# A change to a kernel

A Trainium2 kernel in Tile for eight cores. Each change is traced through the code before it is run; then its result is given, and at the end why.

## The inputs

From the reference program:

~~~python
D_MODEL = 1024
BATCH = 1
SEQ = 512
DEPTH = 2
GRID_W = 64
CTX_LEN = 256
D_MIX = D_MODEL
HEAD_DIM = 64
D_ATT = D_MIX // 4
D_RWKV = D_MIX // 4
D_POOL = D_MIX // 4
D_FOUR = D_MIX - D_ATT - D_RWKV - D_POOL
N_Q_HEADS = D_ATT // HEAD_DIM
N_KV_HEADS = 2
D_KV = N_KV_HEADS * HEAD_DIM
N_RWKV_HEADS = D_RWKV // HEAD_DIM
POOL_WINDOWS = (2, 4, 8, 16)
N_POOL_GROUPS = 4
POOL_GROUP = D_POOL // N_POOL_GROUPS
N_FOUR_GROUPS = 4
FOUR_GROUP = D_FOUR // N_FOUR_GROUPS
DECAY_RANK = 32
ICL_RANK = 32
GATE_RANK = 64
D_FF = 2816
Q_BLOCK = 128
ROPE_THETA = 10000.0
LN_EPS = 1e-5
QK_EPS = 1e-6
GN_EPS = 64e-5
N_SUB = 3
DEEPNORM_ALPHA = (2 * DEPTH) ** 0.25
DEEPNORM_BETA = (8 * DEPTH) ** -0.25
SPLIT_SIZES = (D_ATT, D_KV, D_KV, D_RWKV, D_RWKV, D_RWKV, D_RWKV, D_POOL, D_FOUR)
D_IN = D_ATT + 2 * D_KV + 4 * D_RWKV + D_POOL + D_FOUR
kernel_name = "hybrid_headgroup_dit_block"
F32 = jnp.float32
~~~

The reference program's inputs, by name, type and shape, before any split over the cores:

~~~text
x: bfloat16 [1, 512, 1024]
c: bfloat16 [1, 1024]
ctx: bfloat16 [1, 256, 1024]
c_ctx: bfloat16 [1024]
w_mod: bfloat16 [2, 1024, 9216]
b_mod: bfloat16 [2, 9216]
ln_g: bfloat16 [2, 3, 1024]
ln_b: bfloat16 [2, 3, 1024]
w_ffn_in: bfloat16 [2, 2, 1024, 5632]
w_ffn_out: bfloat16 [2, 2, 2816, 1024]
w_in: bfloat16 [2, 1024, 2048]
q_norm_g: bfloat16 [2, 64]
k_norm_g: bfloat16 [2, 64]
rwkv_mu: bfloat16 [2, 6, 256]
decay_w0: bfloat16 [2, 2, 256]
decay_w1: bfloat16 [2, 2, 256, 32]
decay_w2: bfloat16 [2, 2, 32, 256]
icl_a0: bfloat16 [2, 2, 256]
icl_a1: bfloat16 [2, 2, 256, 32]
icl_a2: bfloat16 [2, 2, 32, 256]
gate_g1: bfloat16 [2, 256, 64]
gate_g2: bfloat16 [2, 64, 256]
k_k: bfloat16 [2, 256]
k_a: bfloat16 [2, 256]
r_k: bfloat16 [2, 4, 64]
gn_g: bfloat16 [2, 256]
gn_b: bfloat16 [2, 256]
pool_w: bfloat16 [2, 4, 64, 64]
pool_scale: bfloat16 [2, 256]
fourier_w: bfloat16 [2, 256, 256]
w_out: bfloat16 [2, 1024, 1024]
~~~

## The kernel

This version passes the check below. Parts that the changes do not touch are left out, as marked.

~~~python
import math
import numpy as np
import concourse.bass as bass
from concourse import mybir
F32, F16, BF, I32 = mybir.dt.float32, mybir.dt.float16, mybir.dt.bfloat16, mybir.dt.int32
A, O, AX_X = mybir.ActivationFunctionType, mybir.AluOpType, mybir.AxisListType.X
G8 = [list(range(8))]
ALL, HEAD = ("core_a", "core_b", "hbm"), ("core_a", "core_b")
ALPHA = 4.0 ** 0.25
CDEC = -math.exp(-0.5)
YS = 1.0 / 64
PSB = {"F": 2, "D": 2, "Q": 2, "A": 2}
# ... lines 13 to 30 left out
def _host_tables():
# ... lines 32 to 58 left out
    for d in range(2):
        st, ic = (strict, incl) if d == 0 else (strict.T, incl.T)
        mg.append(np.block([[st, ic], [st, ic]]))
        lv = []
# ... lines 63 to 77 left out
def kernel(tc, ins, outs):
    nc = tc.nc
    V, S, T, GP, SP = nc.vector, nc.scalar, nc.tensor, nc.gpsimd, nc.sync
# ... lines 81 to 88 left out
    with es:
# ... lines 90 to 95 left out
        def ps(shape, dt=F32, tag="Q"):
            n = 1
            for q in shape[1:]:
                n *= q
            full = pp.tile([128, 512 if dt == F32 else 1024], dt, tag="ps" + tag, name="ps" + tag, bufs=PSB[tag])
            v = full[0:shape[0], 0:n]
            if len(shape) == 3:
                v = v.rearrange("p (a b) -> p a b", a=shape[1])
            elif len(shape) == 4:
                v = v.rearrange("p (a b c) -> p a b c", a=shape[1], b=shape[2])
            return v
# ... lines 107 to 132 left out
            def t(self, shape, dt, name, at=None):
                n = 4 if dt == F32 else 2
                for q in shape[1:]:
                    n *= q
                n = (n + 31) // 32 * 32
                if at is None:
                    at = self.off
                    self.off += n
                    assert self.off <= self.base + self.size, (name, self.off - self.base)
                self.pos[name] = at
                uid[0] += 1
                nm = f"{name}_{uid[0]}"
                return ov.tile(shape, dt, name=nm, tag=nm, offset=at)
        RA = Arena(0, 64 * 1024)
        AA = Arena(64 * 1024, 39 * 1024)
        def bc(ap, axis, n):
            sh = list(ap.shape)
            sh.insert(axis, n)
            return ap.unsqueeze(axis).broadcast_to(sh)
        def gather(dst, src, pat="R p f -> S p R f"):
            with tc.collective(replica_groups=G8, shared_outs=[dst], sems=1) as cc:
                (rs,) = cc.sems
                inc = cc.remote_dma_broadcast_einops(dst, src, remote_sem=rs, repeat=pat)
                cc.wait_inc(rs, inc, acquire=[dst])
        def a2a(dst, src):
            with tc.collective(replica_groups=G8, shared_outs=[dst], sems=1) as cc:
                (rs,) = cc.sems
                inc = cc.remote_dma_broadcast_einops(dst, src, remote_sem=rs, rearrange="R p S f -> S p R f")
                cc.wait_inc(rs, inc, acquire=[dst])
        def after(x, y):
            tc.add_manual_dep(x.ins, y.ins.name, mybir.DependencyInfo(mybir.DependencyClass.NoSync, mybir.DependencyReason.DATA), reason="act table")
        eye = ct([128, 128], F16, "eye")
# ... lines 165 to 198 left out
        cs = slice(0, 64)
        S.dma_start(out=crow[0:8, :], in_=ins["c"][0, :].rearrange("(k p) -> k p", p=128))
        S.dma_start(out=crow[8:16, :], in_=ins["c_ctx"][:].rearrange("(k p) -> k p", p=128))
        GP.dma_start(out=eye[:], in_=cd["eye"][:, :])
        SP.dma_start(out=bm0[0:3, :], in_=bm_src(0, 0))
        wm_load(0, 0, [(RA.t([128, 8, 384], BF, "wm00"), 0, 8)], True)
        S.dma_start(out=xin[0:32, :], in_=ins["ctx"][0, :, :])
        SP.dma_start(out=xin[32:64, :], in_=ins["x"][0, bass.ds(pid * 32, 32), :])
        SP.dma_start(out=xin[64:96, :], in_=ins["x"][0, bass.ds(pid * 32 + 256, 32), :])
        GP.dma_start(out=pra[0:48, :], in_=ins["ln_g"][:, :, :].rearrange("l s (k p) -> (l s k) p", p=128))
        GP.dma_start(out=pra[48:96, :], in_=ins["ln_b"][:, :, :].rearrange("l s (k p) -> (l s k) p", p=128))
        GP.dma_start(out=prb[6:8, cs], in_=ins["decay_w0"][:, 0, :])
        GP.dma_start(out=prb[8:10, cs], in_=ins["icl_a0"][:, 0, :])
        GP.dma_start(out=prb[10:12, cs], in_=ins["k_k"][:, :])
        GP.dma_start(out=prb[12:14, cs], in_=ins["k_a"][:, :])
        GP.dma_start(out=prb[14:16, cs], in_=ins["r_k"][:, 0, :])
        GP.dma_start(out=prb[16:18, cs], in_=ins["pool_scale"][:, :])
        GP.dma_start(out=prb[18:22, :], in_=ins["gn_g"][:, :].rearrange("l (k p) -> (l k) p", p=128))
        GP.dma_start(out=prb[22:26, :], in_=ins["gn_b"][:, :].rearrange("l (k p) -> (l k) p", p=128))
# ... lines 218 to 282 left out
        def run(g):
            for _ in g:
                pass
# ... lines 286 to 301 left out
        def send_h(h, st):
            dst = ap_.tile([128, 8, 8, 32], F16, name="hT" + st, tag="hT" + st, bufs=1)
# ... lines 304 to 330 left out
        def post2(r, p, l, j, st, nxt):
# ... lines 332 to 341 left out
            if nxt is not None:
                gg, bb, _ = mods[nxt[0]]
# ... lines 344 to 357 left out
        def ffn_run(jobs, hooks={}, tail=(), fin=None, fill=(), pre={}):
            AA.reset()
            fb = [{"sl": [AA.t([128, 256], F32, "silu") for _ in range(2)], "act": AA.t([128, 3, 256], F16, "act"),
                   "snd": AA.t([128, 8, 8, 32], F16, "snd"), "rcv": AA.t([128, 8, 8, 32], F16, "rcv")} for _ in range(2)]
            def gu(i, m):
                l, j, st, _ = jobs[i]
# ... lines 364 to 370 left out
                sl = bu["sl"][m % 2]
                S.activation(sl[0:mw, :], pg[0:mw, 0, :], A.Silu)
                V.tensor_tensor(bu["act"][0:mw, m, :], sl[0:mw, :], pg[0:mw, 1, :], O.mult)
            def dn(i):
                l, j, st, _ = jobs[i]
                wd, bu, ga = wdn[l, j], fb[i % 2], mods[l][2]
                for k in range(8):
                    if k % 2 == 0:
                        py = ps([128, 2, 8, 32], tag="D")
# ... lines 380 to 388 left out
            def psum_(i):
                l, j, st, _ = jobs[i]
# ... lines 391 to 527 left out
        def mixer(l, last, nxt):
# ... lines 529 to 534 left out
            st8 = lambda t: t.rearrange("p (s t) -> p s t", s=8)
            st4 = lambda t: t.rearrange("p (s t) -> p s t", s=4)
            H0, H1 = slice(0, 64), slice(64, 128)
            hrow = lambda hf: slice(64 * hf, 64 * hf + 64)
            f3 = lambda t: t.rearrange("p c k -> p (c k)")
            class K:
                pass
            KD = {}
            for kind, nc_, tg in (("c", 2, "D"), ("l", 4, "F")):
                o = K()
                o.n, o.N, o.tg, o.kind = nc_, 64 * nc_, tg, kind
                N = o.N
                o.zA = RA.t([128, 3, N], F16, "zA" + kind)
                o.zB = RA.t([128, 3, N + 2], F16, "zB" + kind)
                o.p2p = RA.t([128, 2 * N + 2], F16, "p2p" + kind)
                KD[kind] = o
            kc, kl = KD["c"], KD["l"]
            pj = {}
            def setup():
                V.memset(kc.zB[H0, :, 0:1], 0.0)
                V.memset(kc.zB[H1, :, 129:130], 0.0)
                V.memset(kl.zB[H0, :, 0:1], 0.0)
                V.memset(kl.zB[H1, :, 257:258], 0.0)
                for o in (kc, kl):
                    V.memset(o.p2p[:, 0:1], 0.0)
                    V.memset(o.p2p[:, 2 * o.N + 1:2 * o.N + 2], 0.0)
            def proj(st):
                hh = hT[st]
                o = kc if st == "c" else kl
                wf = d["wf"]
                if st != "b":
                    pj[o.kind] = ps([128, 2 * o.N])
                o2 = 257 if st == "b" else 1
                p = pj[o.kind][:, o2 - 1:o2 + 255]
                for k in range(8):
                    T.matmul(p, wf[:, k, 0:128], hh[:, k, :], start=k == 0, stop=k == 7)
                yield
                p = ps([128, 256], tag="F")
                for k in range(8):
                    T.matmul(p, wf[:, k, 128:256], hh[:, k, :], start=k == 0, stop=k == 7)
                S.copy(o.p2p[:, o2:o2 + 256], p)
                yield
                for co, cw, units in ((320, 128, (0, 1)), (448, 64, (2,))):
                    p = ps([128, 256], tag="F")
                    for k in range(8):
                        T.matmul(p[0:cw, :], W_[:, k, co:co + cw], hh[:, k, :], start=k == 0, stop=k == 7)
                    for i, u in enumerate(units):
                        rows = hrow(i)
                        s0, s1 = sc[rows, u:u + 1], sc[rows, 3 + u:4 + u]
                        if st == "c":
                            S.activation(o.zA[H0, u, :], p[rows, 0:128], A.Copy, scale=s0)
                            S.activation(o.zA[H1, u, :], p[rows, 128:256], A.Copy, scale=s0)
                            V.tensor_scalar(o.zB[H0, u, 1:130], p[rows, 0:129], s1, None, O.mult)
                            V.tensor_scalar(o.zB[H1, u, 0:129], p[rows, 127:256], s1, None, O.mult)
                        else:
                            hr = H0 if st == "a" else H1
                            S.activation(o.zA[hr, u, :], p[rows, :], A.Copy, scale=s0)
                            if st == "a":
                                S.activation(o.zB[hr, u, 1:257], p[rows, :], A.Copy, scale=s1)
                            else:
                                V.tensor_scalar(o.zB[hr, u, 1:257], p[rows, :], s1, None, O.mult)
                    yield
                if st == "b":
                    V.tensor_copy(kl.zB[H1, :, 0:1], kl.zB[H0, :, 256:257])
                    V.tensor_copy(kl.zB[H0, :, 257:258], kl.zB[H1, :, 1:2])
            at = {}
            def projt_alloc():
                AA.reset()
                at["sendA"] = AA.t([128, 8, 96], F16, "sendA")
                at["sendB"] = AA.t([64, 8, 96], F16, "sendB")
# ... lines 605 to 609 left out
                at["at0"] = AA.off
# ... lines 611 to 617 left out
            def projt(st):
                hh = hT[st]
                i0 = {"a": 0, "b": 2, "c": 4}[st]
                qk, vpf = at["qk"], at["vpf"]
                for i in (i0, i0 + 1):
                    p = ps([128, 320], tag="A")
                    for k in range(8):
                        T.matmul(p, hh[:, k, 128 * (i % 2):128 * (i % 2) + 128], W_[:, k, 0:320], start=k == 0, stop=k == 7)
                    V.tensor_copy(qk[:, i, :], p[:, 0:128])
                    S.copy(vpf[:, i, :], p[:, 128:320])
                    yield
            def qkprep(st):
                i0 = {"a": 0, "b": 2, "c": 4}[st]
                r = slice(2 * i0, 2 * i0 + 4)
                qk = at["qk"][:].rearrange("p i (q c) -> p (i q) c", q=2)[:, r]
                t1, t2, ss = at["qt1"][:, r], at["qt2"][:, r], at["ss"]
                GP.tensor_tensor(t2, qk, qk, O.mult)
                yield
                V.tensor_reduce(ss[:, 0, r], t2, AX_X, O.add)
                yield
                GP.tensor_tensor(t1, qk, d["gc"][:].rearrange("p i q c -> p (i q) c")[:, r], O.mult)
                sw = lambda a, e: a.rearrange("p a (i e) -> p a i e", e=2)[:, :, :, e]
                gs12 = d["gs"][:].rearrange("p i q c -> p (i q) c")[:, r]
                for e in range(2):
                    GP.tensor_tensor(sw(t2, e), sw(qk, 1 - e), sw(gs12, e), O.mult)
                GP.tensor_tensor(t1, t1, t2, O.add)
                S.activation(ss[:, 1, r], ss[:, 0, r], A.Ln, scale=1.0 / 64, bias=eps_t[:, 1:2])
                S.activation(ss[:, 1, r], ss[:, 1, r], A.Exp, scale=-0.5)
                yield
                V.tensor_tensor(at["qk16"][:, r], t1, bc(ss[:, 1, r], 2, 64), O.mult)
                yield
# ... lines 649 to 654 stand in the diff
                N, n, tg, kn = o.N, o.n, o.tg, o.kind
                E = lambda nm, dt=F32: RA.t([128, N], dt, nm + kn)
                cn = lambda t: t.rearrange("p (c t) -> p c t", c=n)
                o.cn = cn
                s2 = RA.t([128, 2 * N], F16, "s2" + kn)
                V.tensor_tensor(s2[:], o.p2p[:, 0:2 * N], o.p2p[:, 2:2 * N + 2], O.add)
                hid = RA.t([128, 2 * N], F16, "hid" + kn)
                V.tensor_tensor(hid[:], pj[kn], s2[:], O.add)
                yield
                o.th = th = RA.t([128, 2 * N], F16, "th" + kn)
                th_(S.activation(th[:], hid[:], A.Tanh, scale=sc[:, 12:13]))
                zs = RA.t([128, 3, N], F16, "zs" + kn)
                o.rkv = rkv = RA.t([128, 3, N], F16, "rkv" + kn)
                V.tensor_tensor(zs[:], o.zB[:, :, 0:N], o.zB[:, :, 2:N + 2], O.add)
                V.tensor_tensor(rkv[:], zs[:], o.zA[:], O.add)
# ... lines 670 to 672 left out
                pw_, pa_ = ps([128, N], tag=tg), ps([128, N], tag=tg)
                for hf in range(2):
                    T.matmul(pw_[hrow(hf), :], w2[0:32, :], th[0:32, N * hf:N * hf + N], start=True, stop=True)
                for hf in range(2):
                    T.matmul(pa_[hrow(hf), :], w2[32:64, :], hid[32:64, N * hf:N * hf + N], start=True, stop=True)
                yield
                lw = E("lw")
                th_(S.activation(lw[:], pw_, A.Tanh, bias=sc[:, 6:7], scale=0.5))
                V.tensor_scalar(lw[:], lw[:], 0.5 * CDEC, 0.5 * CDEC, O.mult, O.add)
                ta = E("ta")
                o.lasttanh = th_(S.activation(ta[:], pa_, A.Tanh, bias=sc[:, 7:8], scale=0.5))
                fk = E("fk")
                S.activation(fk[:], ta[:], A.Identity, scale=sc[:, 9:10], bias=sc[:, 10:11])
                ksq = E("ksq", BF)
                S.activation(ksq[:], k_, A.Square, scale=sc[:, 8:9])
                p = ps([128, N], tag=tg)
# ... lines 689 to 694 left out
                Fc = E("Fc")
                V.tensor_tensor_scan(Fc[:], smask[:, 0:n, :].rearrange("p c t -> p (c t)"), lw[:], 0.0, O.mult, O.add)
                o.tth = tth = RA.t([128, n], F32, "tth" + kn)
                V.tensor_scalar(tth[:], cn(Fc[:])[:, :, 63], 0.5, None, O.mult)
                o.q1 = q1 = E("q1")
                V.tensor_tensor(cn(q1[:]), cn(Fc[:]), bc(tth[:], 2, 64), O.subtract)
                yield
                o.X, o.Y = E("X"), E("Yq")
                V.scalar_tensor_tensor(o.X[:], lw[:], scal[:, 4:5], q1[:], O.mult, O.add)
                V.scalar_tensor_tensor(o.Y[:], lw[:], scal[:, 5:6], q1[:], O.mult, O.add)
                o.kd = kd = E("kd", F16)
                V.tensor_tensor(kd[:], k_, fk[:], O.mult)
                o.lw, o.ta, o.fk = lw, ta, fk
                o.aa = aa = E("aa", F16)
                V.tensor_scalar(aa[:], ta[:], 0.5, 0.5, O.mult, O.add)
            def gatebonus(o):
                kn, N = o.kind, o.N
                sendC = at["sendC"]
                if kn == "c" and last:
                    V.memset(sendC[0:64, :, :, 64:96], 0.0)
                    return
# ... lines 716 to 723 stand in the diff
                    S.mul(sendC[0:64, :, 1, 64:96], st8(p[0:64]), 0.5)
# ... lines 725 to 733 stand in the diff
                    else:
                        V.tensor_tensor(sendC[0:64, 4 * hf:4 * hf + 4, 0, 64:96], st4(p[hrow(hf), :]), st4(v_[hrow(hf), :]), O.mult)
                yield
            def gram(o):
                N, n, tg, kn, cn = o.N, o.n, o.tg, o.kind, o.cn
                r_, k_, v_ = o.rkv[:, 0, :], o.rkv[:, 1, :], o.rkv[:, 2, :]
                E = lambda nm, dt=F32: RA.t([128, N], dt, nm + kn)
                rn = o.rn
                ex(S.activation(rn[:], rn[:], A.Ln, scale=float(2 ** 20)))
                ex(S.activation(rn[:], rn[:], A.Exp, scale=-0.5, bias=eps_t[:, 3:4]))
                Em, Ex, Ep = o.lw, o.ta, o.fk
                ex(S.activation(Em[:], o.X[:], A.Exp, scale=scal[:, 6:7]))
                ex(S.activation(Ex[:], o.Y[:], A.Exp, scale=sg))
                ex(S.activation(Ep[:], o.X[:], A.Exp, scale=sg))
# ... lines 748 to 750 left out
                ex(S.activation(et[:], o.tth[:], A.Exp, scale=2.0))
# ... lines 752 to 757 left out
                o.BKf = BKf = RA.t([128, n, 2, 64], F32, "BKf" + kn)
                V.tensor_tensor(BKf[:, :, 0, :], cn(bv[:]), cn(Em[:]), O.mult)
                V.scalar_tensor_tensor(AR[:, :, 0, :], cn(kk[:]), -1.0, cn(Ex[:]), O.mult, O.mult)
                pl, plt = ps([128, n, 64], tag=tg), ps([128, n, 64], tag=tg)
                for hf in range(2):
                    for c in range(n):
                        T.matmul(plt[hrow(hf), c, :], BKf[hrow(hf), c, 0, :], AR[hrow(hf), c, 0, :], start=True, stop=True)
                for hf in range(2):
                    for c in range(n):
                        T.matmul(pl[hrow(hf), c, :], AR[hrow(hf), c, 0, :], BKf[hrow(hf), c, 0, :], start=True, stop=True)
                yield
                V.tensor_tensor(BKf[:, :, 1, :], cn(o.kd[:]), cn(Em[:]), O.mult)
                V.tensor_tensor(AR[:, :, 1, :], cn(r_), cn(Ep[:]), O.mult)
                o.LT = LT = RA.t([128, n, 64], F16, "LT" + kn)
                V.tensor_tensor(LT[:], plt, bc(maskl[:, 7, :], 1, n), O.mult)
                o.LM = [None] + [RA.t([128, n, 64], F16, f"LM{lv}" + kn) for lv in range(1, 6)]
                nq = n // 2
                o.TB = [[RA.t([128, 2, 2, 64], F16, f"TB{q}" + kn) for q in range(nq)] for _ in range(2)]
                V.tensor_tensor(o.LM[1][:], LT[:], bc(maskl[:, 1, :], 1, n), O.mult)
                for q in range(nq):
                    t0 = o.TB[0][q]
                    cs = slice(2 * q, 2 * q + 2)
                    V.tensor_tensor(t0[:, 0], pl[:, cs, :], bc(maskl[:, 6, :], 1, 2), O.mult)
                    V.tensor_tensor(t0[:, 1], LT[:, cs, :], bc(maskl[:, 0, :], 1, 2), O.mult)
                    tv = t0[:].rearrange("p a c k -> p (a c) k")
                    V.tensor_tensor(tv, tv, bc(eye2[:], 1, 4), O.add)
                yield
                PM = V if kn == "c" else GP
                for lv in range(2, 6):
                    (V if lv == 2 else PM).tensor_tensor(o.LM[lv][:], LT[:], bc(maskl[:, lv, :], 1, n), O.mult)
# ... lines 788 to 790 left out
                o.GM = RA.t([128, 2 * n, 128], F16, "GM" + kn)
# ... lines 792 to 794 left out
                o.UVf = o.UV[:].rearrange("p h c k -> p (h c) k")
                o.BKtf = o.BKt[:].rearrange("p h c k -> p (h c) k")
                o.AXf = o.AX[:].rearrange("p h c a k -> p (h c) (a k)")
                o.et = et
            def gram2(o):
                n, tg, kn, cn = o.n, o.tg, o.kind, o.cn
                eh, AR, BKf, AV, BK16, R0, GM, BKt, AX, UV = o.eh, o.AR, o.BKf, o.AV, o.BK16, o.R0, o.GM, o.BKt, o.AX, o.UV
                PM = V if kn == "c" else GP
                S.mul(AV[:, :, 1, :], cn(o.rkv[:, 2, :]), YS)
                PM.tensor_tensor(AV[:, :, 0, :], AR[:, :, 0, :], bc(eh[:], 2, 64), O.mult)
# ... lines 805 to 823 stand in the diff
                yield
# ... lines 825 to 836 stand in the diff
                nq = n // 2
# ... lines 838 to 843 stand in the diff
                        for c in range(2):
# ... lines 845 to 852 stand in the diff
                        for w in ((1,) if lv == 5 else (0, 1)):
                            for c in range(2):
                                for hf in range(2):
                                    rows = hrow(hf)
                                    if w:
# ... lines 858 to 907 stand in the diff
                n, kn = o.n, o.kind
# ... lines 909 to 952 stand in the diff
                if kind == "c" and last:
                    V.memset(sendA[:, :, 64:96], 0.0)
                    V.memset(at["sendC"][64:128, :, 0, 64:96], 0.0)
                    return
                for w in range(2):
# ... lines 958 to 970 stand in the diff
                        S.activation(ov, iv, A.Copy, scale=sc[64:128, 11:12])
                    else:
                        S.copy(ov, iv)
                    yield
            def att_alloc():
                at["qT"] = AA.t([64, 384], F16, "qT")
                at["atb"] = {nm: [AA.t(sh, dt, nm) for _ in range(2)] for nm, sh, dt in (("mx", [128, 2], F32), ("nm", [128, 1], F32), ("ssum", [128, 2], F32), ("pe", [128, 768], F16), ("rs", [128, 1], F32), ("pT", [128, 6, 128], F16))}
            def attend(j):
                sendA, vpf, qT, kT, atb = at["sendA"], at["vpf"], at["qT"], at["kT"], at["atb"]
                qkv = at["qk16"][:].rearrange("p (i q) c -> p i q c", q=2)
                ta_, tb_ = (j, j + 2) if j < 2 else (4, 5)
                p = ps([128, 128], tag="A")
# ... lines 983 to 988 stand in the diff
                mx, nm, ssum, pe, rs, pT = [atb[x][j % 2] for x in ("mx", "nm", "ssum", "pe", "rs", "pT")]
                pss = []
# ... lines 991 to 999 stand in the diff
                    V.tensor_scalar(nm[:], mx[:, 0:1], -1.0, None, O.mult)
                for i, (c0, W) in enumerate(parts):
                    ex(S.activation(pe[:, c0:c0 + W], pss[i], A.Exp, bias=nm[:], accum_out=ssum[:, i:i + 1]))
                yield
                if len(parts) == 2:
                    V.tensor_tensor(rs[:], ssum[:, 0:1], ssum[:, 1:2], O.add)
                    V.reciprocal(rs[:], rs[:])
                else:
                    V.reciprocal(rs[:], ssum[:, 0:1])
                k0 = parts[0][0]
                V.tensor_scalar(pe[:, k0:768], pe[:, k0:768], rs[:], None, O.mult)
                yield
                p = ps([128, 6, 128], F16, tag="A")
# ... lines 1013 to 1023 stand in the diff
                    S.activation(sendA[0:64, 4 * j:4 * j + 4, 32:64], ov, A.Copy, scale=d1[0:64])
                else:
                    S.activation(sendA[0:64, 0:4, 64:96], ov, A.Copy, scale=d0[0:64])
                    S.activation(sendA[0:64, 4:8, 64:96], ov, A.Copy, scale=d1[0:64])
                yield
            def weave(main, fills, lead=0):
                fills = list(fills)
                def step():
                    while fills:
                        try:
                            next(fills[0])
# ... lines 1035 to 1037 left out
                for _ in range(lead):
                    step()
                for _ in main:
                    step()
                return fills
            def seq(*gens):
                for g in gens:
                    yield from g
            def call(f, *a):
                f(*a)
                return
                yield
            fk, tb = {}, {"tanh": None, "pre": None, "ex": []}
            def ex(x):
                return x
            def th_(x):
                if tb["tanh"] is not None:
                    after(x, tb["tanh"])
                return x
            def begin():
                setup()
                run(proj("c"))
            def mid1():
                fk["c"] = feat(kc)
                projt_alloc()
                next(fk["c"])
                run(projt("c"))
            def lanes(main, gens, w=1):
                gens = list(gens)
                for _ in main:
                    for _ in range(w):
                        for g in list(gens):
                            if next(g, 1) == 1:
                                gens.remove(g)
                return gens
            def expset():
                S.preload_act_table_set("natural_log_exp_and_others")
            def mid2():
# ... lines 1076 to 1119 stand in the diff
                a2a(at["rcA"][:], at["sendA"][:])
            def sendb():
                a2a(at["rcB"][:], at["sendB"][:])
            def post():
                sendA, sendB, sendC, rcA, rcB, rcC = [at[x] for x in ("sendA", "sendB", "sendC", "rcA", "rcB", "rcC")]
                AA.off = at["at0"]
                wa, wr, wF, w4 = wout[l]
                fA = AA.t([128, 4, 96], F16, "fA")
# ... lines 1128 to 1136 left out
                V.tensor_tensor(fF[64:128], pa(rcC[64:128, :, 0, :])[:, :, 0, :], pa(rcC[64:128, :, 0, :])[:, :, 1, :], O.add)
                pc = rcC[0:64].rearrange("p (m h e) a t -> p m h e (a t)", m=2, h=2)
                for h in range(2):
                    V.tensor_tensor(bg[hrow(h)].rearrange("p m a t -> p m (a t)"), pc[:, :, h, 0, :], pc[:, :, h, 1, :], O.add)
                V.tensor_tensor(bg[:, :, 0, :], bg[:, :, 0, :], bc(PB[:, 22 + 2 * l:24 + 2 * l], 2, 96), O.add)
                V.tensor_tensor(fA[:], pa(rcA[:])[:, :, 0, :], pa(rcA[:])[:, :, 1, :], O.add)
# ... lines 1143 to 1146 left out
                S.copy(fF2[:], pF)
                po2 = [ps([128, 4, 96], tag="F") for _ in range(2)]
                def outp(ph):
                    for m in range(8):
                        ms = slice(128 * m, 128 * m + 128)
                        ops = ([(wa[:, h, ms], fA[:, h, :]) for h in range(4)], [(wF[:, h, ms], fF2[:, h, :]) for h in range(2)], [(wr[:, h, ms], fB[:, h, :]) for h in range(2)])[ph]
                        for i, (w_, x_) in enumerate(ops):
# ... lines 1154 to 1157 left out
                for h in range(2):
                    V.tensor_tensor(y[hrow(h)], py_[0:64, :, h, 0, :], py_[0:64, :, h, 1, :], O.add)
                f2 = lambda t: t.rearrange("p h t -> p (h t)")
                S.activation(ysq[:], f2(y[:]), A.Square)
                pm = ps([128, 192], tag="D")
                pe2 = ps([128, 192], tag="D")
                T.matmul(pm, onesg[:], f2(y[:]), start=True, stop=True)
                T.matmul(pe2, onesgb[:], ysq[:], start=True, stop=True)
                S.activation(gv[:, 0], pm, A.Square)
                V.tensor_tensor(f2(yn[:]), f2(y[:]), pm, O.subtract)
                V.tensor_tensor(gv[:, 1], pe2, gv[:, 0], O.subtract)
                V.tensor_scalar(gv[:, 1], gv[:, 1], 0.0, None, O.max)
                ex(S.activation(gv[:, 0], gv[:, 1], A.Ln, bias=eps_t[:, 2:3]))
                ex(S.activation(gv[:, 0], gv[:, 0], A.Exp, scale=-0.5))
                V.tensor_tensor(yn[:], yn[:], bc(PB[:, 18 + 2 * l:20 + 2 * l], 2, 96), O.mult)
                V.tensor_tensor(f2(yn[:]), f2(yn[:]), gv[:, 0], O.mult)
                V.tensor_tensor(yn[:], yn[:], bg[:, :, 0, :], O.add)
                V.tensor_tensor(fB[:], yn[:], bg[:, :, 1, :], O.mult)
                outp(2)
                with tc.manual_schedule(engines={mybir.EngineType.DVE, mybir.EngineType.Pool}):
                    sts = ("a", "b") if last else GR
                    pr = {}
                    def p1(st):
                        o = {"a": 0, "b": 32, "c": 64}[st]
                        r, rs = post1([(po2[mh][:, :, o:o + 32], slice(4 * mh, 4 * mh + 4)) for mh in range(2)], l, 1, st, False)
                        pr[st] = (r, stats(rs))
                    p1(sts[0])
                    for i, st in enumerate(sts):
                        if i + 1 < len(sts):
                            p1(sts[i + 1])
                        post2(*pr[st], l, 1, st, nxt)
                    if not last:
# ... lines 1190 to 1197 left out
        SP.dma_start(out=prb[0:3, cs], in_=ins["rwkv_mu"][0, 0:3, bass.ds(hd * 64, 64)])
        SP.dma_start(out=prb[3:6, cs], in_=ins["rwkv_mu"][1, 0:3, bass.ds(hd * 64, 64)])
        scal = ct([128, 8], F32, "scal")
        SP.dma_start(out=scal[:], in_=cd["scal"][bass.ds(pid, 1), :].broadcast_to([128, 8]))
        d0, d1, sg = scal[:, 0:1], scal[:, 1:2], scal[:, 2:3]
# ... lines 1203 to 1210 left out
        with tc.manual_schedule(engines=MAN):
            V.tensor_copy(eyeb[:], eye[:])
# ... lines 1213 to 1221 left out
            run(modulation(0, 0, 1, bmT[:]))
# ... lines 1223 to 1226 left out
            for i, nm in enumerate(GR):
# ... lines 1228 to 1232 left out
            for st in GR:
                gg, bb, _ = mods[0]
                u0 = wt([128, 8, 32], F32, "u", 2)
                h0 = RA.t([128, 8, 32], F16, "h0" + st)
                V.tensor_tensor(u0[:], xs[st][:], bc(gg[:, SI[st], 0, :], 2, 32), O.mult)
# ... lines 1238 to 1241 left out
            with tc.collective(replica_groups=G8, shared_outs=[hd_[st][:] for st in GR], sems=3) as cc:
                incs = [cc.remote_dma_broadcast_einops(hd_[st][:], h0s[i][:], remote_sem=cc.sems[i], repeat="R p k t -> S p k R t") for i, st in enumerate(GR)]
# ... lines 1244 to 1250 left out
            eyea = ct([128, 128], F16, "eyea")
            eyed = ct([128, 128], F16, "eyed")
# ... lines 1253 to 1305 left out
        RA.off = 18 * 1024 + 512
# ... lines 1307 to 1325 left out
~~~

## The check

Each version is built for the chip and then run in the instruction-level simulator with its race detector on. The run must end, and the outputs must be finite and agree with the reference within bounds. A version can fail by a data race, a semaphore race, a deadlock, NaN or inf, wrong values, a read of memory that it has not written, or a refusal by the build. The simulator fills memory that was never written with NaN and refuses most reads of bytes that still belong to an earlier tile. Tile gives a tile its slot at its first write; tiles of one tag take their slots in the order in which the code first writes them, while other ready work may be reordered; a deadlock over slots is found when the kernel is built.

## Change 1, to the kernel above

~~~diff
--- before.py
+++ after.py
@@ -649,6 +649,7 @@
                 p = ps([128, 256], F16, tag="A")
                 for i in range(2):
                     T.transpose(p[0:64, 128 * i:128 * i + 128], at["qk16"][:, 2 * (i0 + i) + 1, :], eye[:])
+                yield
                 S.copy(at["kT"][:, 128 * i0:128 * i0 + 256], p[0:64, :])
                 yield
             def feat(o):
@@ -716,8 +717,9 @@
                 r_, v_ = o.rkv[:, 0, :], o.rkv[:, 2, :]
                 sg_ = RA.t([128, 2 * N], F16, "sg" + kn, RA.pos["s2" + kn])
                 V.tensor_scalar(sg_[64:128, :], o.th[64:128, :], 0.5, 0.5, O.mult, O.add)
-                p = ps([128, 2 * N], tag="A")
+                p = ps([128, 2 * N], tag="Q")
                 T.matmul(p[0:64], d["w2"][64:128, :], sg_[64:128, :], start=True, stop=True)
+                yield
                 if kn == "l":
                     S.mul(sgt(sendC[0:64, :, 1, 0:64]), gst(p[0:64]), 0.5)
                 else:
@@ -725,9 +727,10 @@
                 yield
                 pr = RA.t([128, N], F16, "prod" + kn)
                 V.tensor_tensor(pr[:], r_, o.kd[:], O.mult)
-                p = ps([128, N], tag="A")
+                p = ps([128, N], tag="Q")
                 for hf in range(2):
                     T.matmul(p[hrow(hf), :], d["rkb"][hrow(hf), :], pr[hrow(hf), :], start=True, stop=True)
+                yield
                 for hf in range(2):
                     if kn == "l":
                         V.tensor_tensor(sendC[0:64, :, 0, 32 * hf:32 * hf + 32], st8(p[hrow(hf), :]), st8(v_[hrow(hf), :]), O.mult)
@@ -805,19 +808,26 @@
                 PM.tensor_tensor(BK16[:].rearrange("p c a t -> p c (a t)"), BKf[:].rearrange("p c a t -> p c (a t)"), bc(eh[:], 2, 128), O.mult)
                 PM.tensor_tensor(R0[:], AR[:, :, 1, :], bc(eh[:], 2, 64), O.mult)
                 et0 = RA.t([64, 2, n], F32, "et0" + kn)
+                ets = RA.t([64, 2 * n], F32, "ets" + kn)
                 S.copy(et0[:, 0, :], o.et[0:64, :])
                 S.copy(et0[:, 1, :], o.et[64:128, :])
+                ef = et0[:].rearrange("p h c -> p (h c)")
+                S.mul(ets[:], ef, d0[0:64])
+                for f in range(2 * n):
+                    S.activation(ets[:, f:f + 1], ef[:, 2 * n - 1 - f:2 * n - f], A.Identity, scale=d1[0:64], bias=ets[:, f:f + 1])
                 o.Dg = RA.t([64, 2 * n, 64], F16, "Dg" + kn)
-                PM.tensor_tensor(o.Dg[:], bc(eye[0:64, 0:64], 1, 2 * n), bc(et0[:].rearrange("p h c -> p (h c)"), 2, 64), O.mult)
+                PM.tensor_tensor(o.Dg[:], bc(eye[0:64, 0:64], 1, 2 * n), bc(ets[:], 2, 64), O.mult)
                 for hf in range(2):
                     p = ps([128, n, 128], tag="D")
                     for c in range(n):
                         T.matmul(p[:, c, :], BKf[hrow(hf), c, :, :].rearrange("p a t -> p (a t)"), AR[hrow(hf), c, :, :].rearrange("p a t -> p (a t)"), start=True, stop=True)
+                    yield
                     V.tensor_tensor(GM[:, hf * n:hf * n + n, :], p, bc(maskg[:], 1, n), O.mult)
                     yield
                 p = ps([128, n, 128], F16, tag="D")
                 for c in range(n):
                     T.transpose(p[:, c, :], AV[:, c, :, :].rearrange("p a t -> p (a t)"), eye[:])
+                yield
                 pv = p.rearrange("p c (h k) -> p c h k", h=2)
                 S.copy(UV[64:128].rearrange("p h c k -> p c h k"), pv[64:128])
                 S.copy(AX[:, :, :, 0, :].rearrange("p h c k -> p c h k"), pv[0:64])
@@ -825,12 +835,15 @@
                 p = ps([128, n, 128], F16, tag="D")
                 for c in range(n):
                     T.transpose(p[:, c, :], BK16[:, c, :, :].rearrange("p a t -> p (a t)"), eye[:])
+                yield
                 S.copy(BKt[:].rearrange("p h c k -> p c h k"), p.rearrange("p c (h k) -> p c h k", h=2))
                 yield
                 p = ps([128, 2 * n, 64], tag="D")
                 for f in range(2 * n):
                     T.matmul(p[0:64, f, :], GM[64:128, f, 0:64], o.UVf[64:128, f, :], start=True, stop=True)
+                yield
                 S.copy(AX[:].rearrange("p h c a k -> p (h c) a k")[:, :, 1, :], p[0:64])
+                transprep(o)
                 yield
             def merges(o):
                 n, tg, kn = o.n, o.tg, o.kind
@@ -838,6 +851,7 @@
                 o.TTf = RA.t([64, 2, n, 64], F16, "TTf" + kn)
                 Yb = [RA.t([128, 2, 64], F16, f"Y{q}" + kn) for q in range(nq)]
                 for lv in range(1, 6):
+                    pys = []
                     for q in range(nq):
                         tb = o.TB[(lv - 1) % 2][q]
                         py = ps([128, 2, 64], tag=tg)
@@ -845,8 +859,12 @@
                             for hf in range(2):
                                 rows = hrow(hf)
                                 T.matmul(py[rows, c, :], o.LM[lv][rows, 2 * q + c, :], tb[rows, 0, c, :], start=True, stop=True)
-                        S.copy(Yb[q][:], py)
-                    yield
+                        pys.append(py)
+                    yield
+                    for q in range(nq):
+                        S.copy(Yb[q][:], pys[q])
+                    yield
+                    pts = []
                     for q in range(nq):
                         tb, Y = o.TB[(lv - 1) % 2][q], Yb[q]
                         pt = ps([128, 2, 2, 64], tag=tg)
@@ -858,50 +876,58 @@
                                         T.matmul(pt[rows, 1, c, :], Y[rows, c, :], tb[rows, 1, c, :], start=True, stop=True)
                                     else:
                                         T.matmul(pt[rows, 0, c, :], tb[rows, 1, c, :], Y[rows, c, :], start=True, stop=True)
+                        pts.append(pt)
+                    yield
+                    for q in range(nq):
+                        tb, pt = o.TB[(lv - 1) % 2][q], pts[q]
                         if lv < 5:
                             V.tensor_tensor(o.TB[lv % 2][q][:], pt, tb[:], O.add)
                         else:
                             for hf in range(2):
                                 V.tensor_tensor(o.TTf[:, hf, 2 * q:2 * q + 2, :], pt[hrow(hf), 1], tb[hrow(hf), 1], O.add)
                     yield
+            def transprep(o):
+                n, kn = o.n, o.kind
+                m = 2 * n
+                o.UVa, o.UVb = RA.t([128, m, 64], F16, "UVa" + kn, RA.pos["BKf" + kn]), RA.t([128, m, 64], F16, "UVb" + kn, RA.pos["BKf" + kn] + 128 * m)
+                for t_, dx in ((o.UVa, d0), (o.UVb, d1)):
+                    S.mul(t_[64:128], o.UVf[64:128], dx[64:128])
             def trans(o):
                 n, tg, kn = o.n, o.tg, o.kind
                 TTff = o.TTf[:].rearrange("p h c k -> p (h c) k")
                 m = 2 * n
-                o.W1 = W1 = RA.t([64, m, 64], F16, "W1" + kn, RA.pos["Fc" + kn])
+                UVa, UVb = o.UVa, o.UVb
                 W1a, W1b = RA.t([64, m, 64], F16, "W1a" + kn, RA.pos["AR" + kn]), RA.t([64, m, 64], F16, "W1b" + kn, RA.pos["AR" + kn] + 128 * m)
-                UVa, UVb = RA.t([128, m, 64], F16, "UVa" + kn, RA.pos["BKf" + kn]), RA.t([128, m, 64], F16, "UVb" + kn, RA.pos["BKf" + kn] + 128 * m)
                 for b in range(m // 4):
                     p = ps([128, 4, 2, 64], tag=tg)
                     sl = slice(4 * b, 4 * b + 4)
                     for q in range(4):
                         T.matmul(p[0:64, q], TTff[:, 4 * b + q, :], o.AXf[:, 4 * b + q, :], start=True, stop=True)
-                    S.copy(W1[:, sl, :], p[0:64, :, 0, :])
-                    V.tensor_copy(o.UVf[0:64, sl, :], p[0:64, :, 1, :])
-                    V.tensor_scalar(W1a[:, sl, :], W1[:, sl, :], d0[0:64], None, O.mult)
-                    V.tensor_scalar(W1b[:, sl, :], W1[:, sl, :], d1[0:64], None, O.mult)
-                    V.tensor_scalar(UVa[:, sl, :], o.UVf[:, sl, :], d0, None, O.mult)
-                    V.tensor_scalar(UVb[:, sl, :], o.UVf[:, sl, :], d1, None, O.mult)
+                    S.activation(W1a[:, sl, :], p[0:64, :, 0, :], A.Copy, scale=d0[0:64])
+                    V.tensor_scalar(UVa[0:64, sl, :], p[0:64, :, 1, :], d0[0:64], None, O.mult)
+                    S.activation(W1b[:, sl, :], p[0:64, :, 0, :], A.Copy, scale=d1[0:64])
+                    V.tensor_scalar(UVb[0:64, sl, :], p[0:64, :, 1, :], d1[0:64], None, O.mult)
                     yield
                 o.MT = MT = RA.t([64, m, 64], F32, "MT" + kn, RA.pos["zA" + kn])
                 o.NN = NN = RA.t([64, m, 64], F32, "NN" + kn, RA.pos["q1" + kn])
+                o.W1 = W1 = RA.t([64, m, 64], F16, "W1" + kn, RA.pos["Fc" + kn])
                 for b in range(m // 4):
                     pm, pn = ps([128, 4, 64], tag="D"), ps([128, 4, 64], tag=tg)
                     for q in range(4):
                         fa = 4 * b + q
                         fb = m - 1 - fa
-                        T.matmul(pm[0:64, q, :], eyea[0:64, 0:64], o.Dg[:, fa, :], start=True, stop=False)
-                        T.matmul(pm[0:64, q, :], eyed[0:64, 0:64], o.Dg[:, fb, :], start=False, stop=False)
-                        T.matmul(pm[0:64, q, :], W1a[:, fa, :], o.BKtf[0:64, fa, :], start=False, stop=False)
+                        T.matmul(pm[0:64, q, :], W1a[:, fa, :], o.BKtf[0:64, fa, :], start=True, stop=False)
                         T.matmul(pm[0:64, q, :], W1b[:, fb, :], o.BKtf[0:64, fb, :], start=False, stop=True)
                     for q in range(4):
                         fa = 4 * b + q
                         fb = m - 1 - fa
                         T.matmul(pn[0:64, q, :], o.BKtf[:, fa, :], UVa[:, fa, :], start=True, stop=False)
                         T.matmul(pn[0:64, q, :], o.BKtf[:, fb, :], UVb[:, fb, :], start=False, stop=True)
-                    S.copy(MT[:, 4 * b:4 * b + 4, :], pm[0:64])
-                    V.tensor_copy(NN[:, 4 * b:4 * b + 4, :], pn[0:64])
-                    yield
+                    V.tensor_tensor(MT[:, 4 * b:4 * b + 4, :], pm[0:64], o.Dg[:, 4 * b:4 * b + 4, :], O.add)
+                    S.copy(NN[:, 4 * b:4 * b + 4, :], pn[0:64])
+                    yield
+                GP.tensor_tensor(W1[:], W1a[:], W1b[:], O.add)
+                GP.tensor_tensor(o.UVf[0:64], UVa[0:64], UVb[0:64], O.add)
                 o.Hs = RA.t([64, m, 64], F32, "Hs" + kn, RA.pos["lw" + kn])
                 o.Hs16 = RA.t([64, m, 64], F16, "Hs16" + kn, RA.pos["fk" + kn])
             def readq(o):
@@ -909,44 +935,62 @@
                 m = 2 * n
                 o.Qa, o.Qb = RA.t([64, m, 64], F16, "Qa" + kn, RA.pos["hid" + kn]), RA.t([64, m, 64], F16, "Qb" + kn, RA.pos["Yq" + kn])
                 for hf in range(2):
-                    p = ps([128, n, 64], tag="D")
+                    p = ps([128, n, 64], tag="Q")
                     for c in range(n):
                         f = n * hf + c
                         T.matmul(p[0:64, c, :], o.W1[:, f, :], o.GM[0:64, f, 64:128], start=True, stop=False)
                         T.matmul(p[0:64, c, :], eye[:, hrow(hf)], o.R0[:, c, :], start=False, stop=True)
+                    yield
                     sl = slice(n * hf, n * hf + n)
                     S.activation(o.Qa[:, sl, :], p[0:64], A.Copy, scale=d0[0:64])
                     S.activation(o.Qb[:, sl, :], p[0:64], A.Copy, scale=d1[0:64])
                     yield
-            def chain(o, dst_last):
+                o.pr = []
+                for b in range(m // 4):
+                    p = ps([128, 256], tag=o.tg)
+                    for i in range(4):
+                        f = 4 * b + i
+                        T.matmul(p[0:64, 64 * i:64 * i + 64], o.UVf[:, f, :], o.GM[:, f, 64:128], start=i == 0, stop=False)
+                    o.pr.append(p)
+                    yield
+            def readst(o, s_):
                 m = 2 * o.n
-                for st in range(m if dst_last is not None else m - 1):
-                    dst = o.Hs[:, st + 1, :] if st < m - 1 else dst_last
+                for i_, (f, q) in enumerate(((s_, o.Qa), (m - 1 - s_, o.Qb))):
+                    T.matmul(o.pr[f // 4][0:64, 64 * (f % 4):64 * (f % 4) + 64], o.Hs16[:, s_, :], q[:, f, :], start=False,
+                             stop=s_ == m - 1 and (m > 4 or i_ == 1))
+            def chain(o, rd):
+                m = 2 * o.n
+                tg = "D" if o.kind == "l" else o.tg
+                for st in range(m - 1):
+                    dst = o.Hs[:, st + 1, :]
                     if st == 0 and o.kind == "c":
                         V.memset(o.Hs[:, 0, :], 0.0)
                         V.tensor_copy(dst, o.NN[:, 0, :])
-                        continue
-                    p = ps([128, 64], tag=o.tg)
-                    T.matmul(p[0:64, :], o.MT[:, st, :], o.Hs[:, st, :], start=True, stop=True)
-                    V.tensor_tensor(dst, p[0:64, :], o.NN[:, st, :], O.add)
-                    if st == 2 or st == 6:
-                        S.copy(o.Hs16[:, st - 2:st + 2, :], o.Hs[:, st - 2:st + 2, :])
-                    yield
-            def readout(o):
+                    else:
+                        p = ps([128, 64], tag=tg)
+                        T.matmul(p[0:64, :], o.MT[:, st, :], o.Hs[:, st, :], start=True, stop=True)
+                        yield
+                        V.tensor_tensor(dst, p[0:64, :], o.NN[:, st, :], O.add)
+                    if rd:
+                        S.copy(o.Hs16[:, st, :], o.Hs[:, st, :])
+                    yield
+                    if rd and st and st >= rd:
+                        for x in range(0 if st == rd else st - 1, st):
+                            readst(o, x)
+            def readout(o, s0):
                 n, m, sendB = o.n, 2 * o.n, at["sendB"]
                 if o.kind == "c" and last:
                     V.memset(sendB[:, :, 64:96], 0.0)
                     return
+                if s0 == m - 1 or s0 == 0:
+                    S.copy(o.Hs16[:, s0:m, :], o.Hs[:, s0:m, :])
+                else:
+                    S.copy(o.Hs16[:, m - 1:m, :], o.Hs[:, m - 1:m, :])
+                for x in range(s0, m):
+                    readst(o, x)
                 for b in range(m // 4):
-                    p = ps([128, 256], tag=o.tg)
-                    for i in range(4):
-                        f = 4 * b + i
-                        cs = slice(64 * i, 64 * i + 64)
-                        T.matmul(p[0:64, cs], o.UVf[:, f, :], o.GM[:, f, 64:128], start=True, stop=False)
-                        T.matmul(p[0:64, cs], o.Hs16[:, f, :], o.Qa[:, f, :], start=False, stop=False)
-                        T.matmul(p[0:64, cs], o.Hs16[:, m - 1 - f, :], o.Qb[:, f, :], start=False, stop=True)
                     off = 64 if o.kind == "c" else 32 * b
-                    (S.copy if b == 0 else V.tensor_copy)(sendB[0:64, :, off:off + 32], st8(p[0:64, :]))
+                    (S.copy if b == 0 else V.tensor_copy)(sendB[0:64, :, off:off + 32], st8(o.pr[b][0:64, :]))
             def fourpool(kind):
                 sendA, sendB, vpf = at["sendA"], at["sendB"], at["vpf"]
                 i0, n, W = (0, 4, 512) if kind == "l" else (4, 2, 256)
@@ -958,13 +1002,15 @@
                     tb = ((dftl, dftc), (bandl, bandc))[w][kind == "c"]
                     co = (128, 64)[w]
                     fu = AA.t([64, W], F16, f"fu{w}" + kind)
-                    p = ps([128, W], tag="A")
+                    p = ps([128, W], tag="Q")
                     for i in range(n):
                         T.matmul(p[0:64, :], vpf[:, i0 + i, co:co + 64], tb[:, i, :], start=i == 0, stop=i == n - 1)
+                    yield
                     S.copy(fu[:], p[0:64, :])
                     yield
-                    p = ps([128, W], tag="A")
+                    p = ps([128, W], tag="Q")
                     T.matmul(p[64:128, :], (dfth, d["pw"])[w][:], fu[:], start=True, stop=True)
+                    yield
                     dst = (at["sendC"][:, :, 0, :], sendA)[w]
                     ov, iv = (sgt(dst[64:128, :, 0:64]), gst(p[64:128, :])) if kind == "l" else (dst[64:128, :, 64:96], st8(p[64:128, :]))
                     if w:
@@ -983,6 +1029,7 @@
                 T.matmul(p[0:64, :], qkv[:, ta_, 0, :], eyea[:], start=True, stop=False)
                 T.matmul(p[0:64, :], qkv[:, tb_, 0, :], eyed[:], start=False, stop=True)
                 qs = slice(128 * j, 128 * j + 128)
+                yield
                 S.copy(qT[:, qs], p[0:64, :])
                 yield
                 parts = ((0, 512), (512, 256)) if j < 2 else ((512, 256),)
@@ -991,9 +1038,10 @@
                 for i, (c0, W) in enumerate(parts):
                     p = ps([128, W], tag="A")
                     T.matmul(p, qT[:, qs], kT[:, c0:c0 + W], start=True, stop=True)
+                    pss.append(p)
+                yield
+                for i, p in enumerate(pss):
                     V.reduce_max(mx[:, i:i + 1], p, axis=AX_X)
-                    pss.append(p)
-                yield
                 if len(parts) == 2:
                     V.tensor_scalar(nm[:], mx[:, 0:1], mx[:, 1:2], -1.0, O.max, O.mult)
                 else:
@@ -1013,11 +1061,13 @@
                 i0 = k0 // 128
                 for i in range(i0, 6):
                     T.transpose(p[:, i, :], pe[:, 128 * i:128 * i + 128], eye[:])
+                yield
                 V.tensor_copy(pT[:, i0:6, :], p[:, i0:6, :])
                 yield
                 po_ = ps([128, 128], tag="A")
                 for i in range(i0, 6):
                     T.matmul(po_[0:64, :], vpf[:, i, 0:64], pT[:, i, :], start=i == i0, stop=i == 5)
+                yield
                 ov = st4(po_[0:64, :])
                 if j < 2:
                     S.activation(sendA[0:64, 4 * j:4 * j + 4, 0:32], ov, A.Copy, scale=d0[0:64])
@@ -1076,44 +1126,39 @@
                 run(seq(proj("a"), projt("a")))
                 run(fk["c"])
                 expset()
-                fk["kc"] = seq(gram(kc), gram2(kc), merges(kc), trans(kc), chain(kc, None), *([] if last else [readq(kc)]))
+                fk["kc"] = seq(gram(kc), gram2(kc), merges(kc), trans(kc), chain(kc, 0), *([] if last else [readq(kc)]), call(readout, kc, 0))
                 fk["att"] = seq(qkprep("c"), qkprep("a"))
-                next(fk["kc"])
                 next(fk["kc"])
             def rest():
                 with tc.manual_schedule(engines=MAN):
                     rest_()
             def rest_():
                 kcf, attf = fk["kc"], fk["att"]
-                lanes(proj("b"), [kcf])
+                pb = proj("b")
+                next(pb)
+                lanes(pb, [kcf])
                 S.preload_act_table_set("silu_and_others")
-                sd = fourpool("l")
-                lanes(feat(kl), [kcf, projt("b")])
+                lanes(feat(kl), [kcf, projt("b")], 2)
                 expset()
                 att_alloc()
                 att = seq(attf, *([] if last else [attend(2)]), qkprep("b"), attend(0), attend(1), call(senda))
-                oth = seq(fourpool("c"), gatebonus(kc), sd, gatebonus(kl), call(sendc))
-                left = lanes(seq(gram(kl), gram2m(), trans(kl)), [kcf, att, oth])
-                for _ in kcf:
-                    pass
-                p = ps([128, 64], tag=kc.tg)
+                oth = seq(fourpool("c"), gatebonus(kc), fourpool("l"), gatebonus(kl), call(sendc))
+                left = lanes(gram(kl), [kcf, att, oth], 2)
+                left = lanes(seq(merges(kl), trans(kl)), [gram2(kl)] + left)
+                run(kcf)
+                p = ps([128, 64], tag="D")
                 T.matmul(p[0:64, :], kc.MT[:, 3, :], kc.Hs[:, 3, :], start=True, stop=True)
                 V.tensor_tensor(kl.Hs[:, 0, :], p[0:64, :], kc.NN[:, 3, :], O.add)
-                left = lanes(chain(kl, None), left + [readq(kl)])
+                rq = readq(kl)
+                left = lanes(chain(kl, 4), [rq] + left)
+                run(rq)
+                readout(kl, 6)
+                sendb()
                 for g in left:
                     run(g)
-                readout(kc)
-                readout(kl)
-                sendb()
                 if not last:
                     run(modulation(1, 0, 3, PA[:, 117:126]))
                 post()
-            def gram2m():
-                g2, mg_ = gram2(kl), merges(kl)
-                for i, _ in enumerate(mg_):
-                    next(g2, None)
-                    yield
-                run(g2)
             def sendc():
                 a2a(at["rcC"][:].rearrange("p s a t -> p s (a t)"), at["sendC"][:].rearrange("p s a t -> p s (a t)"))
             def senda():
~~~

### Trace

1. Hunks in order, no judgement.
- qkprep: a yield between the A-tag transposes and `S.copy(at["kT"]...)`.
- gatebonus and fourpool: PSUM tag "A" becomes "Q", with yields before evacuation.
- gram2: new `ets`, `Dg` built from it, yields, and `transprep(o)` at the end.
- merges: matmuls and evacuations separated by yields (`pys`, `pts`).
- trans: W1a/W1b/UVa/UVb come straight from PSUM; `Dg` is added by V; W1 and UVf[0:64] are rebuilt on GP.
- readq: tag Q, then `o.pr` banks in `o.tg`. New `readst`; chain and readout are rewritten.
- attend: yields. mid2: one `next(fk["kc"])` instead of two. rest_: new interleaving, `gram2m` gone, `sendb()` earlier.

2. Tag A. Do two lanes hold it together? In rest_, `projt("b")` shares its lane with feat and kcf, which use F, D and Q. Later only `att` uses A. attend holds at most two (`pss`) and reads both before `p = ps([128, 6, 128], F16, tag="A")`. The two slots suffice.

3. Tag Q. `pj["l"]` holds one slot until `V.tensor_tensor(hid[:], pj[kn], s2[:], O.add)` in feat(kl), and `oth` starts after that. Then oth holds at most one and readq(kc) or readq(kl) at most one. readq(kl) starts after `run(kcf)`. At most two are live.

4. `ets`. For kl, 2n = 8. f=0: ets[0] = d0·ef[0] + d1·ef[7]; f=3 pairs with ef[4]; f=7 pairs with ef[0]. The removed matmuls gave d0·Dg[fa] + d1·Dg[m-1-fa], which is the same. The in-place bias reads its column before writing it, and the next instruction uses another column. V adding PSUM pm to SBUF Dg has one PSUM input, which is legal. `S.mul(ets[:], ef, d0[0:64])` passes a [64,1] pointer; the Trainium skill allows a per-partition pointer scale for an ACTIVATE. Whether this helper takes one is not printed.

5. Overlays. For kl, BKf is 4·2·64·4 = 2048 B; UVa is 1024 B and UVb starts at +1024. transprep writes rows 64:128 there. The GM matmuls and the BK16 product, BKf's last reads, come earlier in gram2. W1 needs 1024 B and Fc has 1024 B. Qa in hid and Qb in Yq are 1024 B each; NN's 2048 B at q1 covers q1 and X and stops at Yq. The later gatebonus reads th, s2, rkv and kd, none of them overlaid.

6. Does trans(kl) read UVa or AX before gram2(kl) has made them? merges(kl) yields 5·4 = 20 times. gram2 has 4+2+2+2 = 10 yields and finishes on lane step 11. Its transprep runs in step 10. The order holds.

7. UVf[0:64] and W1 are written after trans's last yield, by GP. `for _ in main` exhausts trans, so the code runs before readq is stepped. UVa+UVb equals the old value if d0+d1 = 1; the mirrored use of d0/d1 as direction selectors fits that, though their table is left out.

8. Accumulation in pr. i=0 has start=True and clears the bank's bits on rows 0:64; i=1..3 find clear bits in disjoint columns and overwrite. readst then adds. The Trainium skill on PSUM names exactly this idiom. Each pr tile owns its bank. MATMULs keep order on the queue; MAN's definition is left out, so that PE is traced in order is not shown. The stop flag falls on s_=7 in both banks for kl, and on the second matmul for kc.

9. chain(kl, 4): Hs16[st] is copied at each st. At st=4, readst(0..3) runs; at st=5, 4; at st=6, 5. readout(kl, 6) copies Hs16[7] and reads 6 and 7. All eight states are used once. Is pr ready at st=4? Ten chain yields precede it; readq needs 4+2 yields and ends at step 7. It is ready. For kc, `readout(kc, 0)` copies 0:4 and reads all four. Qb at m-1-s_ matches the old index.

10. Tag F: pr(kl) takes both slots until readout. chain(kl) moved to D, oth uses Q and att uses A, so no F request falls in between; modulation comes after readout.

11. Tag D. Could kc's `pm, pn`, both D, meet a D tile held by gram2(kl)? Then S.copy of NN could sit in front of the S.copy that frees gram2's tile. kc counts with printed yields: gram 2, gram2 10, merges 20, so pm/pn come in step 34. By gram2(kl)'s start kc has done 1+3+6+4 = 14 steps, so gram2's holds face kc steps 15 to 24. Unseen yields in feat or gram would have to move this by about nine. In that window kc holds one D tile and gram2 one, which fits.

12. mid2. After one `next`, gram(kc) stops at its first yield; if the `pl, plt` matmuls are issued by then and neither is read, both D slots stay held until rest. The older version called `next` a second time. Any D tile written in between and evacuated by an in-order V would then close a cycle. dn uses D, but what runs between mid2 and rest, and the tag inside stats, are left out. Within the printed rest_, `next(pb)` uses Q and F only, then kcf reads them. This stays an open risk.

13. Exchanges. senda needs fourpool's write to sendA. With `last` false, fourpool(c) 8 + gatebonus(kc) 4 + fourpool(l) 8 finishes at step 20, while att reaches senda at 6+6+9+6+18+1 = 46. With `last` true it is 8 against 37. Both share every lane, so the write comes first. sendb now precedes the leftovers, but sendB is written only by readout(kc), inside kcf, and readout(kl). Both come earlier. sendc follows its own generator's writes.

14. Leftovers dropped by `lanes(feat(kl), [kcf, projt("b")], 2)`: projt has 2 yields and gets at least 6 steps. kcf is kept by name. Nothing is lost.

15. Weighing. No printed line gives a certain fault. The riskiest new access is the deferred accumulation in pr, closed by `start=i==0` on a bank of its own and by seven readq steps against ten chain yields. The main remaining danger is a build-time deadlock if the two D slots are left held after mid2, then the pointer argument of S.mul. The forecast is a pass.

Verdict before the run: it passes the check (chance of passing: 66 in 100).

### Result

The version passed the check.

## Why change 1 passed

A near version read memory that it had not written, or went out of bounds:

~~~text
concourse.bass_interp.WorkerFailure: Worker process crashed during simulation: 1 (exit code 1), 2 (exit code 1), 3 (exit code 1), 5 (exit code 1), 6 (exit code 1), 8 (exit code 1)
Worker 1 raised RuntimeError: Attempt to read data for sbuf tensor sendB_44_1029 (id: 127) accessed memory that's potentially conflicting with
- silu_32_354 (line 145, id: 84)
~~~

From that version to this one:

~~~diff
--- before.py
+++ after.py
@@ -956,7 +956,7 @@
             def readst(o, s_):
                 m = 2 * o.n
-                for f, q in ((s_, o.Qa), (m - 1 - s_, o.Qb)):
+                for i_, (f, q) in enumerate(((s_, o.Qa), (m - 1 - s_, o.Qb))):
                     T.matmul(o.pr[f // 4][0:64, 64 * (f % 4):64 * (f % 4) + 64], o.Hs16[:, s_, :], q[:, f, :], start=False,
-                             stop=s_ == m - 1)
+                             stop=s_ == m - 1 and (m > 4 or i_ == 1))
             def chain(o, rd):
                 m = 2 * o.n
@@ -1127,5 +1127,5 @@
                 run(fk["c"])
                 expset()
-                fk["kc"] = seq(gram(kc), gram2(kc), merges(kc), trans(kc), chain(kc, 0))
+                fk["kc"] = seq(gram(kc), gram2(kc), merges(kc), trans(kc), chain(kc, 0), *([] if last else [readq(kc)]), call(readout, kc, 0))
                 fk["att"] = seq(qkprep("c"), qkprep("a"))
                 next(fk["kc"])
~~~

It holds because every part of `sendB` is written before `sendb()` reads all of it. The old `rest_` called `readout(kc)` before `sendb()`. The change drops that line, so the context third, columns 64:96, now depends on `call(readout, kc, 0)` at the end of `fk["kc"]`. That call stands outside the `last` condition, so the memset also runs in the last layer, and `run(kcf)` empties the generator before `readout(kl, 6)` and `sendb()`.

The near version's `fk["kc"]` ended at `chain(kc, 0)`, and `readout(kl, 6)` fills only columns 0:64. Its message, a read of `sendB_44_1029` that conflicts with `silu_32_354`, fits. After `AA.reset()`, `sendA` takes 8·96·2 = 1536 bytes, so `sendB` spans 1536 to 3072. The feed-forward's second `silu` buffer spans 1024 to 2048, and that it is the tile named is likely. The rule, that most reads of bytes still held by an earlier tile are refused, comes from the stated check and the message.

The changed `stop` flag belongs to the restored path. With m = 4 both `s_` = 3 matmuls fall in one bank, so only the second stops. With m = 8 they fall in two banks. The near version never issued `readst` for kc, so its old flag was not run there.

On a chip. No chip run of this version is shown, and a pass in the simulator leaves that open.

The trace in hindsight. Step 13 decided it: "sendB is written only by readout(kc), inside kcf, and readout(kl)", both before `sendb()`. Step 8 gave the stop flags correctly.

Step 5 is false in "The later gatebonus reads th, s2, rkv and kd, none of them overlaid": gatebonus does not read `s2`; it puts `sg_` on that offset and reads `sg_`.

Step 11 weighed kc's D tiles only against gram2(kl) and left out kc's `o.pr`, also tag D; it takes one slot for one yield, then `readout` frees it. Its count also leaned on left-out yields.

Step 12 is also loose in "`next(pb)` uses Q and F only": that step only writes `pj["l"]`, tag Q, and the first F tile comes in the next step of `pb`, still before kcf is stepped.

Step 12's doubt over two D slots held after mid2, step 4's over the pointer in `S.mul` and step 8's over MAN rested on lines or helpers that are not printed; the pass settles them for the build and the simulator.

To carry over. When a reordering drops a direct call that filled one slice of a send buffer, list the writers of every column range, in both arms of a flag such as `last`, and check that the generator now carrying the write is exhausted before the send.
